# A change to a kernel

A Trainium2 kernel in raw Bass. Each change is traced through the code before it is run; then its result is given, and at the end why.

## The inputs

From the reference program:

~~~python
D_MODEL = 1024
BATCH = 1
SEQ = 1024
DEPTH = 1
DEC_BATCH = 8
DEC_SEQ = 1
PAST_LEN = 8192
PAGE_SIZE = 128
D_ATTN = D_MODEL // 2
D_CONV = D_MODEL // 2
N_HEADS = 8
HEAD_DIM = D_ATTN // N_HEADS
N_KV_HEADS = N_HEADS
N_IDX_HEADS = 8
IDX_DIM = 64
TOPK_MAX = 256
CONV_W = 31
N_BUCKETS = 32
MAX_DISTANCE = 128
Q_BLOCK = 128
EPS = 1e-6
D_IN_PROJ = 2 * D_ATTN + 2 * N_KV_HEADS * HEAD_DIM + N_IDX_HEADS * IDX_DIM + IDX_DIM + N_IDX_HEADS + 3 * D_CONV
kernel_name = "hymba_dsa_conformer_decode_step"
_drawn_inputs = setup_inputs
def setup_inputs(seed: int = 0) -> dict:
    key = jax.random.key(seed)
    ks = jax.random.split(key, 20)
    n_pages = PAST_LEN // PAGE_SIZE
    n_phys = (DEC_BATCH * n_pages * 5) // 4
    nrm = jax.random.normal
    f32 = jnp.float32
    x_prompt = nrm(ks[0], (BATCH, SEQ, D_MODEL), f32)
    x_sample = nrm(ks[1], (DEC_BATCH, DEC_SEQ, D_MODEL), f32)
    cache_k = nrm(ks[2], (DEPTH, n_phys, PAGE_SIZE, N_KV_HEADS, HEAD_DIM), f32)
    cache_v = nrm(ks[3], (DEPTH, n_phys, PAGE_SIZE, N_KV_HEADS, HEAD_DIM), f32)
    cache_k_idx = nrm(ks[4], (DEPTH, n_phys, PAGE_SIZE, IDX_DIM), f32)
    state_conv = 0.5 * nrm(ks[5], (DEPTH, DEC_BATCH, CONV_W - 1, D_CONV), f32)
    page_table = jax.random.permutation(ks[6], n_phys)[:DEC_BATCH * n_pages].reshape(DEC_BATCH, n_pages).astype(jnp.int32)
    rel_bias = 0.5 * nrm(ks[7], (N_BUCKETS, N_HEADS), f32)
    norm_g = 1.0 + 0.05 * nrm(ks[8], (DEPTH, D_MODEL), f32)
    w_in = nrm(ks[9], (DEPTH, D_MODEL, D_IN_PROJ), f32) * (D_MODEL ** -0.5)
    q_norm_g = 1.0 + 0.05 * nrm(ks[10], (DEPTH, HEAD_DIM), f32)
    k_norm_g = 1.0 + 0.05 * nrm(ks[11], (DEPTH, HEAD_DIM), f32)
    dw_w = nrm(ks[12], (DEPTH, CONV_W, D_CONV), f32) * (CONV_W ** -0.5)
    dw_b = 0.02 * nrm(ks[13], (DEPTH, D_CONV), f32)
    ln_g = 1.0 + 0.05 * nrm(ks[14], (DEPTH, D_CONV), f32)
    ln_b = 0.02 * nrm(ks[15], (DEPTH, D_CONV), f32)
    w_out = nrm(ks[16], (DEPTH, D_ATTN + D_CONV, D_MODEL), f32) * ((D_ATTN + D_CONV) ** -0.5)
    return {'x_prompt': x_prompt, 'x_sample': x_sample, 'cache_k': cache_k, 'cache_v': cache_v,
            'cache_k_idx': cache_k_idx, 'state_conv': state_conv, 'page_table': page_table,
            'rel_bias': rel_bias, 'norm_g': norm_g, 'w_in': w_in, 'q_norm_g': q_norm_g,
            'k_norm_g': k_norm_g, 'dw_w': dw_w, 'dw_b': dw_b, 'ln_g': ln_g, 'ln_b': ln_b,
            'w_out': w_out}
def setup_inputs(seed=0):
    import zlib
    import numpy as np
    out = dict(_drawn_inputs(seed))
    spreads = {}
    factors = {'rel_bias': 3.054, 'q_norm_g': 8.0, 'dw_b': 5.588, 'ln_g': 3.714, 'ln_b': 8.0}
    for name, (base, spread) in spreads.items():
        noise = np.random.default_rng([zlib.crc32(name.encode()), seed]).standard_normal(out[name].shape)
        drawn = base * np.exp(spread * noise) if base else spread * noise
        out[name] = jnp.asarray(drawn.astype(out[name].dtype))
    for name, factor in factors.items():
        out[name] = (out[name] * factor).astype(out[name].dtype)
    return out
~~~

## The kernel

This version passes the check below. Parts that the changes do not touch are left out, as marked.

~~~python
import concourse.bass as bass
from concourse import mybir
F32 = mybir.dt.float32
BF16 = mybir.dt.bfloat16
U16 = mybir.dt.uint16
U32 = mybir.dt.uint32
I32 = mybir.dt.int32
ALU = mybir.AluOpType
ACT = mybir.ActivationFunctionType
AXX = mybir.AxisListType.X
P = 128
D = 1024
KC = D // P
SEQ = 1024
NT = SEQ // P
NB = 8
ROWS = SEQ + NB
H = 8
HD = 64
DA = H * HD
TOPK = 256
PAST = 8192
PAGE = 128
# ... lines 24 to 26 left out
CW = 31
# ... lines 28 to 31 left out
BAND = 2 * P
FW = 3 * P
# ... lines 34 to 91 left out
class PsumPlan:
    def __init__(self, nc, units):
        self.units = units
        self.fs = {u: nc.alloc_semaphore(f"psum_full_{u}") for u in units}
        self.ds = {u: nc.alloc_semaphore(f"psum_drained_{u}") for u in units}
# ... lines 97 to 99 left out
        before = [(self.ds[u], self.n[u]) for u in self.units if self.n[u] and self.units[u] & self.units[unit]]
# ... lines 101 to 103 left out
    def full(self, tag):
        u, n = self.at[tag]
        return self.fs[u], n
    def drained(self, tag):
        u, n = self.at[tag]
        return self.ds[u], n
    def fill_sem(self, tag):
        return self.fs[self.at[tag][0]]
    def drain_sem(self, tag):
        return self.ds[self.at[tag][0]]
def build(nc, offs, x_prompt, x_sample, cache_k, cache_v, cache_ki, state_conv, page_table, rel_bias, norm_g,
# ... lines 115 to 117 left out
    scd = nc.dram_tensor("decode_scores", [NB * PAST], F32, kind="Internal").ap()
    tpd = nc.dram_tensor("bias_rows", [H, P * FW], F32, kind="Internal").ap()
# ... lines 120 to 129 left out
    def sb(name, shape, dt, off=None):
        return nc.alloc_sbuf_tensor_at(name, shape, dt, offset=region(nbytes(shape, dt)) if off is None else off)
# ... lines 132 to 134 left out
    rV = region(NT * 512 * 4)
# ... lines 136 to 138 left out
    rSC = region(4480 * 4)
    rKI = region(SEQ * 4)
    rTP = region(H * BAND * 4)
    rKV = region(8256)
# ... lines 143 to 153 left out
    qiT = sb("qiT", [P, 4, SEQ], F32, rQI)
# ... lines 155 to 157 left out
    kiN = sb("kiN", [P, NT, 2, HD], F32, rGC + 4096)
# ... lines 159 to 162 left out
    rows34 = sb("rows34", [CW + 3, 512], F32, rGC + 14080)
    kiS = sb("kiS", [NB, HD], F32, rGC + 16128)
# ... lines 165 to 167 left out
    mk = sb("mk", [P, 2, 512], F32, rGC + 8192)
    stN = sb("stN", [120, 2, 512], F32, rGC + 8192)
# ... lines 170 to 177 stand in the diff
    selnew = sb("selnew", [NB, P], F32, rSC + 1536)
    SC = sb("SC", [P, 4480], F32, rSC)
    kiT = sb("kiT", [P, SEQ], F32, rKI)
    TP = sb("TP", [P, H, BAND], F32, rTP)
    zN = sb("zN", [P, 2, 512], F32, rKV)
    nsq = sb("nsq", [P, 512], F32, rKV + 4096)
    ulast = sb("ulast", [CW - 1, 512], F32, rKV)
    unew = sb("unew", [NB, 512], F32, rKV + 4096)
    xs = sb("xs", [NB, D], F32, rKV)
    eqm = sb("eqm", [P, SEQ], BF16, rKV)
    junk = sb("junk", [P, SEQ], BF16, rKV + 4096)
# ... lines 189 to 207 left out
    def sk(name, shape, dt):
        o = kat[0]
        kat[0] += (nbytes(shape, dt) + 31) // 32 * 32
# ... lines 211 to 217 stand in the diff
    mcum = sb("mcum", [P, SEQ], U16, rQZ)
    rSD = region((SEG + 1) * 4)
# ... lines 220 to 226 left out
    ident = const("ident")
# ... lines 228 to 236 left out
    wI = sb("wI", [P, NT, 8], F32)
# ... lines 238 to 260 left out
    ix = sk("ix", [P, 8, 16], F32)
# ... lines 262 to 277 left out
    def sc(i):
        a = sum((j + 1) * P for j in range(2, i))
        return SC[:, a:a + (i + 1) * P]
    ps = nc.alloc_psum_tensor("ps", [P, 8, 512], F32)
# ... lines 282 to 284 left out
    plan = PsumPlan(nc, units)
    bank = {u: min(b) for u, b in units.items()}
    def pt(tag):
        return ps[:, bank[plan.at[tag][0]], :]
    def pair_of(tag, n):
        b = bank[plan.at[tag][0]]
        return ps[:, b:b + 2, :].rearrange("p b n -> p (b n)")[:, 0:n]
    sem = nc.alloc_semaphore
# ... lines 293 to 310 left out
    tp_out = sem("tp_out")
    tp_in = sem("tp_in")
# ... lines 313 to 316 left out
    ct_used = sem("ct_used")
    cleared = sem("cleared")
    qb_ready = sem("qb_ready")
    wb_ready = sem("wb_ready")
    snew_ready = sem("snew_ready")
# ... lines 322 to 328 stand in the diff
    cand_ready = sem("cand_ready")
    act_counted = sem("act_counted")
    pool_step = sem("pool_step")
# ... lines 332 to 335 left out
    u_done = sem("u_done")
# ... lines 337 to 358 left out
    ROW_GROUPS = ["qi", "v"]
    THIRD = ROWS // 3
    PIECES = 12
    QI_PIECES = [2, 5, 8, 11, 0, 1, 3, 4, 6, 7, 9, 10]
    def piece_rows(m):
        a = m % 3 * THIRD
# ... lines 365 to 371 stand in the diff
    DVE_BLOCKS = (5, 3)
    NA = len(ACT_BLOCKS)
    DVE_CHUNKS = [0, 1, 2, 3]
    NTAP = len(DVE_CHUNKS) * CW
# ... lines 376 to 379 left out
    V_AT = [42, 46, 50, 54]
    Y = [(t, half) for t in list(range(NT - 1, 0, -1)) + [NT, 0] for half in range(2)]
# ... lines 382 to 391 stand in the diff
    block.__enter__()
    @block.tensor
    def _(pe):
        seen = {}
        def wait(s, v):
            if seen.get(s.name, 0) < v:
                seen[s.name] = v
                pe.wait_ge(s, v)
        def begin(tag, unit):
            for s, v in plan.take(tag, unit):
                wait(s, v)
            return pt(tag)
        def mm(out, lhsT, rhs, start=True, stop=True):
            return nc.tensor.matmul(out, lhsT, rhs, start=start, stop=stop)
# ... lines 406 to 408 left out
        for t in range(NT):
            wait(x_normed, t + 1)
            for half in range(2):
# ... lines 412 to 414 left out
                last.then_inc(plan.fill_sem(("xt", t, half)), 1)
        wait(x_normed, NT + 1)
        o = begin(("xt", NT, 0), "b4")
        for k in range(KC):
            last = tr(o[:, k * NB:(k + 1) * NB], xs[:, k * P:(k + 1) * P], NB)
        last.then_inc(plan.fill_sem(("xt", NT, 0)), 1)
        wait(chan_in, 16 * 4)
        o = begin("chw", "b5")
        for c in range(4):
# ... lines 424 to 439 stand in the diff
            gi = ORDER.index(g)
            wait(w_in_sem[gi % 2], 16 * (gi // 2 + 1))
            c, a = m // 3, m % 3 * THIRD
            o = begin(("zt", g, m), f"b{ring[0] % 4}")
            ring[0] += 1
            for k in range(KC):
                last = mm(o[:, 0:THIRD], W[:, gi % 2, k, c * P:(c + 1) * P], xT[:, k, a:a + THIRD], k == 0, k == KC - 1)
            last.then_inc(plan.fill_sem(("zt", g, m)), 1)
        def back_to_rows(g):
            for m in range(2, PIECES, 3):
                wait(*plan.drained(("zt", g, m)))
# ... lines 451 to 454 left out
            last.then_inc(plan.fill_sem(("z", g, NT)), 1)
        def ki_transpose(t):
            wait(*plan.drained(("z", "kw", t)))
            o = begin(("kt", t), f"b{4 + t % 2}")
            tr(o[:, 0:P], kiN[:, t, :, :].rearrange("p a d -> p (a d)")).then_inc(plan.fill_sem(("kt", t)), 1)
# ... lines 460 to 466 left out
        mm(o[0:H, 0:FW], rb[0:NBK, 0:H], oneh[:, :]).then_inc(plan.fill_sem("tp"), 1)
        def last_rows(c):
            wait(u_done, 3 * c + 3)
            o = begin("cp", "b6") if c == 0 else pt("cp")
            last = tr(o[0:CW - 1, c * P:(c + 1) * P], uT[:, c, SEQ:SEQ + CW - 1])
            last.then_inc(plan.fill_sem("cp") if c == 3 else last_rows_read, 1)
# ... lines 473 to 478 left out
        def index_operands():
# ... lines 480 to 487 left out
            last.then_inc(plan.fill_sem("Qb"), 1)
            wait(wb_ready, 1)
            o = begin("Wb", "b5")
            mm(o[:, 0:16], wrep[:].rearrange("b a h -> b (a h)"), const("selpb", NB)).then_inc(plan.fill_sem("Wb"), 1)
        def own_score():
            wait(snew_ready, 1)
            o = begin("sn", "b6")
            mm(o[:, 0:1], selnew[:, :], sn[:, 8:9]).then_inc(plan.fill_sem("sn"), 1)
        for j, m in enumerate(QI_PIECES):
            transposed("qi", m)
            if j == 1:
                last_rows(3)
            if j == 4:
                back_to_rows("qi")
            if j == 5:
                wait(made["decode_u"], 1)
                o = begin("urow", "b7")
                for c in range(4):
                    last = tr(o[0:NB, c * P:(c + 1) * P], sT[:, 1, c, :])
# ... lines 507 to 514 stand in the diff
            o = begin(("dw", n), "b7")
# ... lines 516 to 522 stand in the diff
                src = ct[:, ch % 4].rearrange("p (j d c) -> p d j c", d=2, c=32)
# ... lines 524 to 551 stand in the diff
            transposed("gc", m)
        def equal_before():
            wait(made["equals_counted"], 1)
            o = begin("eqoff", "b6")
            mm(o[:, 0:1], const("strict"), dC[:, SEG:SEG + 1]).then_inc(plan.fill_sem("eqoff"), 1)
        def chosen_before():
            wait(made["chosen_counted"], 1)
            o = begin("off", "b7")
            mm(o[:, 0:1], const("strict"), dC[:, SEG:SEG + 1]).then_inc(plan.fill_sem("off"), 1)
        def rank_row(s):
# ... lines 562 to 565 left out
            mm(o[:, :], OH[r:r + 32, b % 2, tl * P:(tl + 1) * P], dM[r:r + 32, 0:SEG]).then_inc(plan.fill_sem(("gr", s)), 1)
        def rank_pages(q):
# ... lines 568 to 572 left out
            last.then_inc(plan.fill_sem(("pages", q)), 1)
        def norm_transpose(n):
# ... lines 575 to 581 left out
            last.then_inc(plan.fill_sem(("tr", g, t)), 1)
        def mean_of(tag, c_ap, n, unit, stat):
# ... lines 584 to 586 left out
            last.then_inc(plan.fill_sem((stat, tag)), 1)
        def sl(half):
            return slice(half * 512, (half + 1) * 512)
        def row_variances(half):
# ... lines 591 to 595 left out
            last.then_inc(plan.fill_sem(("vc", half)), 1)
        def spread_rows(half):
# ... lines 598 to 602 left out
            last.then_inc(plan.fill_sem(("rs", half)), 1)
        for n, (g, t) in enumerate(NORMED):
# ... lines 605 to 617 left out
            if n == 11:
                wait(taps_done, NTAP)
# ... lines 620 to 632 left out
        def scores(p):
# ... lines 634 to 638 left out
            L = (i + 1) * P
# ... lines 640 to 642 left out
            for a in range(0, L, 512):
                b = min(a + 512, L)
                for e in range(2):
                    r = slice(64 * e, 64 * e + 64)
                    last = mm(o[e][:, a:b], qT[r, h // 2, i * P:(i + 1) * P], kT[r, h // 2, a:b])
                    if b == L:
                        last.then_inc(plan.fill_sem(("S", 2 * p + e)), 1)
        def probs_transpose(n, grp):
# ... lines 651 to 655 left out
            last.then_inc(plan.fill_sem(("pt", n, grp)), 1)
# ... lines 657 to 748 left out
        def project(u, k, unit):
# ... lines 750 to 763 left out
            if k == KC - 1:
                last.then_inc(plan.fill_sem(("y", u)), 1)
# ... lines 766 to 787 left out
    def _(act):
        def copy(out, in_, tag, scale=1.0, func=ACT.Copy):
            act.wait_ge(*plan.full(tag))
            nc.scalar.activation(out, in_, func, scale=scale).then_inc(plan.drain_sem(tag), 1)
# ... lines 792 to 795 left out
        for t in range(NT + 1):
            act.wait_ge(x_in[t], 16)
            src = xn[:, t, :] if t < NT else xs[:, :]
# ... lines 799 to 801 left out
            nc.scalar.activation(sqj[0:n, :], src, ACT.Square, accum_out=ss[0:n, t:t + 1]).then_inc(x_sq, 1)
# ... lines 803 to 810 left out
        for t in range(NT + 1):
            tag = ("z", "kw", t)
            act.wait_ge(*plan.full(tag))
            if t < NT:
                nc.scalar.activation(kiN[:, t], pt(tag)[:, 0:HD].unsqueeze(1).broadcast_to([P, 2, HD]), ACT.Copy)
                nc.scalar.activation(wI[:, t, :], pt(tag)[:, HD:HD + 8], ACT.Copy, scale=8 ** -0.5).then_inc(plan.drain_sem(tag), 1)
            else:
                nc.scalar.activation(kiS[:, :], pt(tag)[0:NB, 0:HD], ACT.Copy)
                nc.scalar.activation(wS[:, :], pt(tag)[0:NB, HD:HD + 8], ACT.Copy, scale=8 ** -0.5).then_inc(plan.drain_sem(tag), 1)
# ... lines 820 to 823 left out
        def sample_row(g, func):
# ... lines 825 to 829 left out
            nc.scalar.activation(srow[:, :], pt(tag)[0:NB, :], func).then_inc(plan.drain_sem(tag), 1)
            act.wait_ge(*plan.drained(tag))
            nc.scalar.activation(ss[0:NB, 15:16], ss[0:NB, 14:15], ACT.Copy).then_inc(srow_done, 1)
# ... lines 833 to 839 left out
        for c in range(4):
# ... lines 841 to 843 left out
            for m in range(3 * c, 3 * c + 3):
                a, n = piece_rows(m)
                if m >= 2:
                    act.wait_ge(u_done, m - 1)
                piece_out("glua", m, glua_r[:, m % 2, 0:n], sT[:, 1], ACT.Copy)
        for j, m in enumerate(QI_PIECES):
            a, n = piece_rows(m)
            if j == 2:
                copy(ulast[:, :], pt("cp")[0:CW - 1, :], "cp")
            if j == 5:
                sample_row("qi", ACT.Copy)
            if j == 6:
                copy(unew[:, :], pt("urow")[0:NB, :], "urow")
            piece_out("qi", m, qiT[:, m // 3, a:a + n], sx, ACT.Copy)
        def scores_out(n):
            act.wait_ge(*plan.full(("dw", n)))
            if n >= 4:
                act.wait_ge(scd_out[n // 2 % 2], 64 * (n // 4))
            nc.scalar.activation(sc16[n // 2 % 2][:, :, n % 2, :], pt(("dw", n))[0:16, :].rearrange("p (j c) -> p c j", c=32),
# ... lines 863 to 868 stand in the diff
            act.wait_ge(drelu_done, n + 1)
            nc.scalar.activation(ss[0:NB, 15:16], ss[0:NB, 14:15], ACT.Copy).then_inc(plan.drain_sem(("ds", n)), 1)
            if n >= 1:
# ... lines 872 to 907 stand in the diff
                    copy(V[:, m, :], pt(("z", g, m)), ("z", g, m))
            if g == "ga":
                a, n = piece_rows(m)
                piece_out(g, m, gaT[:, m // 3, a:a + n], sT[:, 2], ACT.Silu)
# ... lines 912 to 918 stand in the diff
                s = sc(i)
                last = nc.scalar.activation(sgj[:, j, 0:s.shape[1]], s, ACT.Sign, bias=candn[:, j:j + 1].bitcast(F32),
                                            accum_out=acnt[:, j:j + 1])
            last.then_inc(act_counted, 1)
            while ev < evacuated_after(r):
                evacuate(*DURING_SEARCH[ev])
                ev += 1
        while ev < len(DURING_SEARCH):
            evacuate(*DURING_SEARCH[ev])
            ev += 1
        def norm_out(n):
            g, t = NORMED[n]
            if t < NT:
                dst = kT if g == "k" else qT
# ... lines 933 to 937 left out
                copy(dst[:, :, t * P:(t + 1) * P], pt(("tr", g, t)).rearrange("p (c n) -> p c n", c=4), ("tr", g, t),
                     scale=1.0 if g == "k" else -HD ** -0.5)
# ... lines 940 to 968 left out
        def exps(n):
            i, h = STEPS[n]
            L = (i + 1) * P
# ... lines 972 to 1007 left out
    def _(v):
        steps = [0]
        vec = nc.vector
# ... lines 1011 to 1036 left out
        for ch in range(8):
            last = vec.tensor_scalar(pidx[:, ch, :], pageF[:], 8.0, float(ch), ALU.mult, ALU.add)
# ... lines 1039 to 1041 left out
        link(vec.tensor_copy(PTf[:, 4:5], const("segbase")))
        v.wait_ge(*plan.drained(("z", "kw", NT)))
        vec.tensor_copy(wrep[:], wS[:, :].unsqueeze(1).broadcast_to([NB, 16, 8])).then_inc(wb_ready, 1)
# ... lines 1045 to 1052 stand in the diff
            for m in range(lo, hi):
                c, j = DVE_CHUNKS[m // CW], m % CW
                if m == 0:
                    v.wait_ge(uzero_done, 1)
                    v.wait_ge(*plan.drained("chw"))
                    v.wait_ge(ki_stored, 32)
                if j == 0:
                    v.wait_ge(u_done, 3 * c + 3)
                src = uT[:, c, j:j + SEQ]
                acc_ = ctmp[:, m // CW % 2, :]
                if j == 0:
                    ins = vec.tensor_scalar(acc_, src, chw[:, c, 0:1], chw[:, c, CW:CW + 1], ALU.mult, ALU.add)
                else:
                    v.wait_ge(taps_done, m)
                    if j == CW - 1:
                        if c < 3:
                            v.wait_ge(last_rows_read, c + 1)
                        else:
                            v.wait_ge(*plan.full("cp"))
                    ins = vec.scalar_tensor_tensor(conv[:, c, :] if j == CW - 1 else acc_, src, chw[:, c, j:j + 1], acc_, ALU.mult, ALU.add)
                ins.then_inc(taps_done, 1)
        taps(0, CW + 24)
# ... lines 1075 to 1081 stand in the diff
            src = pt("Qb")[r, 0:64].rearrange("p (d h a) -> p a d h", d=2, h=8)
            last = vec.tensor_copy(Qb[r, :, :, pb, :], src)
            if pb == 3:
                last.then_inc(plan.drain_sem("Qb"), 1)
# ... lines 1086 to 1090 left out
        vec.tensor_tensor(Wb[:].rearrange("p a b c -> p b a c"), pt("Wb")[:, 0:16].rearrange("p (b a) -> p b a", b=4).unsqueeze(3).broadcast_to([P, 4, 4, 4]),
                          const("maskw").rearrange("p (b c) -> p b c", b=4).unsqueeze(2).broadcast_to([P, 4, 4, 4]), ALU.mult).then_inc(plan.drain_sem("Wb"), 1)
# ... lines 1093 to 1095 left out
        link(vec.tensor_tensor(tmp, srow[:, :].rearrange("p (h d) -> p h d", h=H), kiS[:, :].unsqueeze(1).broadcast_to([NB, H, HD]), ALU.mult))
        link(vec.reduce_sum(sn[:, 0:8], tmp, AXX))
        link(vec.tensor_scalar(sn[:, 0:8], sn[:, 0:8], 0.0, HD ** -0.5, ALU.max, ALU.mult))
        link(vec.tensor_tensor(sn[:, 0:8], sn[:, 0:8], wS[:, :], ALU.mult))
# ... lines 1100 to 1119 stand in the diff
        link(vec.memset(c32[:].rearrange("p a b -> p (a b)"), 0.0))
        for i in range(2, NT):
            v.wait_ge(causal_done, i - 1)
        def count(op, against, first):
            for j in range(first, 7):
# ... lines 1125 to 1127 left out
                last = vec.tensor_scalar((eqm, junk)[j % 2][:, 0:s.shape[1]], s, against(j), 0.0, op, ALU.add,
# ... lines 1129 to 1173 left out
        def mask(j):
            s = rows[j]
            L = s.shape[1]
# ... lines 1177 to 1186 left out
        vec.tensor_tensor_scan(dC[:], dE[:], dE[:], 0.0, ALU.add, ALU.max).then_inc(made["equals_counted"], 1)
        def chosen():
            v.wait_ge(*plan.full("eqoff"))
            vec.tensor_tensor(dsc[:, 0:1], cnt[:, 6:7], pt("eqoff")[:, 0:1], ALU.subtract).then_inc(plan.drain_sem("eqoff"), 1)
# ... lines 1191 to 1193 left out
            vec.tensor_tensor_scan(dC[:], dM[:], dM[:], 0.0, ALU.add, ALU.max).then_inc(made["chosen_counted"], 1)
        pos = ix[:, 0, :]
        def ranks():
            v.wait_ge(*plan.full("off"))
            vec.tensor_copy(dsc[:, 1:2], pt("off")[:, 0:1]).then_inc(plan.drain_sem("off"), 1)
# ... lines 1199 to 1205 left out
        def positions(s):
# ... lines 1207 to 1210 left out
            vec.tensor_scalar(pv3[:].rearrange("p a b -> p (a b)"), pt(("gr", s)), const("rank")[:, tl:tl + 1], 0.0, ALU.is_le, ALU.add,
                              accum_out=pos[:, tl * 8 + b:tl * 8 + b + 1]).then_inc(plan.drain_sem(("gr", s)), 1)
        def pages(q):
            tag = ("pages", q)
            v.wait_ge(*plan.full(tag))
            vec.tensor_copy(ptr[:].rearrange("p (t b) c -> p b t c", t=2)[:, 2 * q:2 * q + 2],
                            pt(tag)[:, 0:20].rearrange("p (b t c) -> p b t c", b=2, t=2)).then_inc(plan.drain_sem(tag), 1)
# ... lines 1218 to 1246 left out
        def norm(n):
# ... lines 1248 to 1265 left out
            dst = zq[:, :].rearrange("p (h d) -> p h d", h=H) if (g, t) == ("q", NT) else o
# ... lines 1267 to 1316 left out
        def decode_piece(n):
# ... lines 1318 to 1360 left out
            if n == AT["logits"]:
                vec.scalar_tensor_tensor(LG[:].rearrange("p t b h -> p (t b h)"), LG[:].rearrange("p t b h -> p (t b h)"), HD ** -0.5,
                                         LB[:].rearrange("p t b h -> p (t b h)"), ALU.mult, ALU.add).then_inc(made["logits"], 1)
            if n == AT["own_flag"] + 1:
                v.wait_ge(*plan.full("isn"))
                vec.tensor_copy(s64[:, 0:1], pt("isn")[0:64, 0:1]).then_inc(plan.drain_sem("isn"), 1)
            if n == AT["own_logit"]:
                v.wait_ge(*plan.full("ln"))
                v.wait_ge(*plan.drained("isn"))
                vec.tensor_tensor(s64[:, 16:24], pt("ln")[0:64, 0:8], const("i64h", 64), ALU.mult).then_inc(plan.drain_sem("ln"), 1)
# ... lines 1371 to 1373 left out
            if n == AT["rows"]:
                v.wait_ge(*plan.full("lt"))
                vec.tensor_copy(LT[:, :], pt("lt")[0:64, 0:TOPK]).then_inc(plan.drain_sem("lt"), 1)
# ... lines 1377 to 1389 left out
            if n == AT["own_value"]:
                v.wait_ge(*plan.full("pn"))
                vec.tensor_copy(pn8[:, 8:16], pt("pn")[0:NB, 0:8]).then_inc(plan.drain_sem("pn"), 1)
                v.wait_ge(*plan.drained("pn"))
                vr = zsr[:, 2, :].rearrange("p (h d) -> p h d", h=H)
                vec.tensor_tensor(vr, vr, pn8[:, 8:16].unsqueeze(2).broadcast_to([NB, H, HD]), ALU.mult).then_inc(made["own_value"], 1)
            if n in (V_AT[1] + 1, V_AT[3] + 1):
# ... lines 1397 to 1399 left out
                vec.tensor_tensor(mk[:, half, :].rearrange("p (h d) -> p h d", h=H), pt(("pv", half)).rearrange("p (h d) -> p h d", h=H),
                                  const("head").unsqueeze(2).broadcast_to([P, H, HD]), ALU.mult).then_inc(plan.drain_sem(("pv", half)), 1)
                v.wait_ge(*plan.drained(("pv", half)))
                vec.memset(dsc[:, 4:5], 0.0).then_inc(made["row_masked"], 1)
            if n == AT["mix"] + 1:
                v.wait_ge(*plan.full("mixa"))
                vec.tensor_tensor(mixS[:, 0:4, :].rearrange("p c b -> p (c b)"), pt("mixa")[:, 0:32], sT[:, 2].rearrange("p c b -> p (c b)"),
                                  ALU.mult).then_inc(plan.drain_sem("mixa"), 1)
# ... lines 1408 to 1410 left out
        def attn_out(j):
# ... lines 1412 to 1414 left out
            vec.tensor_tensor(g, g, pt(("rr", i)).rearrange("p (c n) -> p c n", c=4), ALU.mult).then_inc(plan.drain_sem(("rr", i)), 1)
            v.wait_ge(*plan.full(("o", i)))
            v.wait_ge(*plan.drained(("rr", i)))
            vec.tensor_tensor(qT[:, :, i * P:(i + 1) * P], g, pt(("o", i)).rearrange("p (c n) -> p c n", c=4), ALU.mult).then_inc(plan.drain_sem(("o", i)), 1)
            v.wait_ge(*plan.drained(("o", i)))
            vec.memset(dsc[:, 3:4], 0.0).then_inc(at_ready, 1)
        def scale_rows(half):
            c_ap = half_of(conv, half)
            v.wait_ge(*plan.full(("rs", half)))
            vec.tensor_tensor(c_ap, c_ap, pt(("rs", half)).unsqueeze(1).broadcast_to([P, 4, 512]), ALU.mult) \
                .then_inc(plan.drain_sem(("rs", half)), 1)
            v.wait_ge(*plan.drained(("rs", half)))
            vec.memset(dsc[:, 6:7], 0.0).then_inc(lnn, 1)
        def residual(u):
# ... lines 1429 to 1432 left out
            vec.tensor_tensor(resid[u % 2][0:r, :], resid[u % 2][0:r, :], pt(("y", u))[0:r, :], ALU.add).then_inc(plan.drain_sem(("y", u)), 1)
        for m in range(PIECES - 4, PIECES):
            v.wait_ge(*plan.drained(("zt", "gc", m)))
        v.wait_ge(zn_out[0], zn_stored(16))
        v.wait_ge(zn_out[1], zn_stored(17))
        v.wait_ge(tp_in, 16)
        def minimum(n):
            i, h = STEPS[n]
            L = (i + 1) * P
# ... lines 1442 to 1453 left out
            vec.tensor_tensor_reduce(out=Pm[:, n % 3, 0:L], in0=s, in1=m, scale=1.0, scalar=3.0e38, op0=ALU.add, op1=ALU.min,
                                     accum_out=mn[:, n % 4:n % 4 + 1]).then_inc(plan.drain_sem(("S", n)), 1)
# ... lines 1456 to 1471 left out
        for u in range(sum(1 for a in Y_ADD if a < len(STEPS)), len(Y)):
            residual(u)
# ... lines 1474 to 1480 stand in the diff
        def load_cached(n):
            for ch in range(4 * n, 4 * n + 4):
# ... lines 1483 to 1486 left out
                else:
                    g.wait_ge(ct_ready, ch - 3)
                pool.indirect_dma_start(out=cin[:, ch % 4, :], out_offset=None, in_=pages_ap,
                                        in_offset=bass.IndirectOffsetOnAxis(ap=pidx[:, ch % 8, ch // 8:ch // 8 + 1], axis=0),
                                        bounds_check=NPHYS * 8 - 1, oob_is_err=False).then_inc(cin_in[ch % 4], 16)
# ... lines 1492 to 1497 left out
        for m in range(PIECES):
            a, n = piece_rows(m)
            g.wait_ge(*plan.drained(("zt", "glua", m)))
            g.wait_ge(*plan.drained(("zt", "glub", m)))
            d = uT[:, m // 3, CW - 1 + a:CW - 1 + a + n]
            pool.tensor_tensor(d, d, glua_r[:, m % 2, 0:n], ALU.mult).then_inc(u_done, 1)
        g.wait_ge(u_done, PIECES)
        for n in range(2, 8):
# ... lines 1506 to 1516 stand in the diff
        def fetch(src, col, dst, done):
            pool.indirect_dma_start(out=dst, out_offset=None, in_=src.rearrange("a n k h d -> (a n k) (h d)"),
                                    in_offset=bass.IndirectOffsetOnAxis(ap=idx[:, col:col + 1], axis=0),
                                    bounds_check=NPHYS * PAGE - 1, oob_is_err=False).then_inc(done, 16)
# ... lines 1521 to 1541 left out
    def _(sp):
        nstore = [0]
        def keep(dst, src):
            sp.dma_start(dst, src).then_inc(store, 16)
# ... lines 1546 to 1550 left out
        sp.dma_start(gqB[:, 0, :], kg[0:1, :].broadcast_to([P, HD])).then_inc(small_in, 16)
        sp.dma_start(gqB[:, 1, :], qg[0:1, :].broadcast_to([P, HD])).then_inc(small_in, 16)
        sp.dma_start(oneh[:, :], consts[0:NBK, offs["onehot"][0]:offs["onehot"][0] + FW]).then_inc(small_in, 16)
# ... lines 1554 to 1558 left out
        for j, src in enumerate((dw_w[0], dw_b, ln_g, ln_b)):
            dst = rows34[0:CW, :] if j == 0 else rows34[CW + j - 1:CW + j, :]
            sp.dma_start(dst, src).then_inc(chan_in, 16)
        def load_w(gi):
            g = ORDER[gi]
            a, n = COLS[g]
            if gi >= 2:
                before = ORDER[gi - 2]
                sp.wait_ge(*plan.full(("zt", before, QI_PIECES[-1] if before == "qi" else PIECES - 1) if before in TRANSPOSED else ("z", before, NT)))
# ... lines 1568 to 1574 left out
            sp.wait_ge(*plan.drained(("z", "kw", t)))
        sp.dma_start(ki_p[0, 0].rearrange("(t p) d -> p t d", p=P), kiN[:, :, 0, :]).then_inc(ki_stored, 16)
        sp.dma_start(ki_s[0, :, 0, :], kiS[:, :]).then_inc(ki_stored, 16)
# ... lines 1578 to 1585 stand in the diff
        sp.wait_ge(*plan.drained("urow"))
        sp.dma_start(conv_s[0, :, CW - 2, :], unew[:, :]).then_inc(un_out, 16)
        load_w(4)
        for n in range(1, 8, 2):
# ... lines 1590 to 1592 left out
            for pb in range(4):
                row = 2 * pair + pb // 2
                dst = bass.AP(scd.tensor, row * PAST + (pb % 2) * 32 * PAGE, [[16, 4], [64, 64], [1, 16]])
                sp.dma_start(dst, sc16[pair % 2][4 * pb:4 * pb + 4].rearrange("p c f j -> p (c f) j")).then_inc(scd_out[pair % 2], 16)
        sp.wait_ge(scd_out[0], 128)
# ... lines 1598 to 1603 stand in the diff
        sp.wait_ge(srow_done, 2)
        sp.dma_start(v_s[0, :, 0].rearrange("b h d -> b (h d)"), srow[:, :]).then_inc(srow_out, 16)
        load_w(6)
# ... lines 1607 to 1611 left out
        for n, (g, t) in enumerate(NORMED):
            if g == "k":
                sp.wait_ge(zn_ready, n + 1)
                src = zN[0:P if t < NT else NB, n % 2, :]
                if t < NT:
                    dst = k_p[0, 0, t * P:(t + 1) * P].rearrange("t h d -> t (h d)")
                else:
                    dst = k_s[0, :, 0].rearrange("b h d -> b (h d)")
                sp.dma_start(dst, src).then_inc(zn_out[n % 2], 16)
# ... lines 1621 to 1641 left out
        for u, (t, half) in enumerate(Y):
# ... lines 1643 to 1645 left out
            dst = y_p[0, t * P:(t + 1) * P, cs] if t < NT else y_s[:, 0, cs]
            sp.dma_start(dst, resid[u % 2][0:r, :]).then_inc(y_out[u % 2], 16)
# ... lines 1648 to 1676 left out
~~~

## The check

Each version is built for the chip and then run in the instruction-level simulator with its race detector on. The run must end, and the outputs must be finite and agree with the reference within bounds. A version can fail by a data race, a semaphore race, a deadlock, NaN or inf, wrong values, a read of memory that it has not written, or a refusal by the build. The simulator fills memory that was never written with NaN and refuses most reads of bytes that still belong to an earlier tile. The race detector takes semaphore waits and drains, with what follows from them, as order. Queue order serves between TensorE's matmuls and transposes, except in the row-tile case below; on another engine it does not order a compute instruction's write after an earlier compute instruction's read, whatever the distance. It also counts as data races, when nothing orders them, two engines on one PSUM bank and 32-partition quadrant, reads included; two matmuls from different row tiles of one tiling mode into one bank and quadrant; and two Pool instructions in which different Q7 cores both read or both write the same 16 partitions, the cores being counted from each operand's start partition. A wait on an engine's compute instruction covers its earlier compute instructions. Most reads of SBUF or PSUM bytes last written under another tensor's name are refused, padding included.

## Change 1, to the kernel above

~~~diff
--- before.py
+++ after.py
@@ -170,8 +170,8 @@
     stT = sb("stT", [P, 4, 240], F32, rGC + 12288)
     tprow = sb("tprow", [H, FW], F32, rV)
     sqj = sb("sqj", [P, D], F32, rV + 12288)
-    relu = sb("relu", [P, 2, 1024], F32, rV)
-    sc16 = [sb("sc16a", [16, 32, 2, 16], F32, rKV), sb("sc16b", [16, 32, 2, 16], F32, rV + 8192)]
+    relu = sb("relu", [P, 4, 512], F32, rTP)
+    sc16 = [sb("sc16a", [16, 32, 2, 16], F32, rKV), sb("sc16b", [16, 32, 2, 16], F32, rSC + 12800)]
     uT = sb("uT", [P, 4, CW - 1 + SEQ], F32, rU)
     conv = uT[:, :, CW - 1:CW - 1 + SEQ]
     oneh = sb("oneh", [NBK, FW], F32, rSC)
@@ -211,7 +211,6 @@
         assert kat[0] <= rKI + SEQ * 4
         return sb(name, shape, dt, o)
     rQZ = region(4 * P * 4)
-    qz = sb("qz", [P, 2, 2, P], F32, rQZ)
     resid = [sb("resid0", [P, 512], F32, rQZ), sb("resid1", [P, 512], F32, rKV + 6144)]
     vrow = sb("vrow", [P, 512], F32, rSC + 12800)
     vslot = [KVr[:, 0, :], KVr[:, 1, :], KVr[:, 2, :], vrow[:, :]]
@@ -322,7 +321,6 @@
     drelu_done = sem("drelu_done")
     scd_out = [sem(f"scd_out{i}") for i in range(2)]
     sd_in = sem("sd_in")
-    qz_ready = sem("qz_ready")
     relu_used = sem("relu_used")
     causal_done = sem("causal_done")
     masks_done = sem("masks_done")
@@ -365,7 +363,18 @@
         return a, min(THIRD, SEQ - a)
     RANKED = [(b, tl) for tl in range(2) for par in range(2) for b in range(par, NB, 2)]
     STEPS = [(i, h) for i in range(NT - 1, -1, -1) for h in range(H)]
-    INDEX_STEPS = [(i, h) for i in range(2, NT) for h in range(H)]
+    CHUNKS = [(i, hp, a) for i in range(2, NT) for hp in range(H // 2) for a in range(0, (i + 1) * P, 512)]
+    def width(n):
+        i, hp, a = CHUNKS[n]
+        return min(512, (i + 1) * P - a)
+    FIRST_SLOT, SLOTS = 2, NT + 1
+    def chunks_in(s):
+        k, n = s - FIRST_SLOT, SLOTS - FIRST_SLOT
+        return range(max(k, 0) * len(CHUNKS) // n, max(k + 1, 0) * len(CHUNKS) // n)
+    def halves(s):
+        c = chunks_in(s)
+        return c[:len(c) // 2], c[len(c) // 2:]
+    EVACUATED_EARLY = NT + 1
     DURING_SEARCH = [("v", m) for m in range(9)] + [("ga", m) for m in range(PIECES)] + [("gc", m) for m in range(PIECES)]
     BITS = 31
     ACT_BLOCKS = (7, 6, 4, 2)
@@ -382,10 +391,8 @@
     YEARLY = 8
     Y_FROM, Y_RATE = 34, 2
     Y_ADD = [Y_FROM + (8 * u + 7) // Y_RATE + 1 for u in range(YEARLY)]
-    def cached_before(n):
-        return min(8, (n + 1) // 5)
     def evacuated_after(r):
-        return min(len(DURING_SEARCH), (r + 1) * 33 // 32)
+        return min(len(DURING_SEARCH), EVACUATED_EARLY + r + 1)
     def zn_stored(n):
         return 16 * sum(1 for j in range(n % 2, n + 1, 2) if NORMED[j][0] == "k")
     block = nc.Block()
@@ -424,16 +431,18 @@
             last = tr(o[:, c * (CW + 3):(c + 1) * (CW + 3)], rows34[:, c * P:(c + 1) * P], CW + 3)
         last.then_inc(plan.fill_sem("chw"), 1)
         ring = [0]
-        def natural(g, t):
+        def natural(g, t, banks=4, between=None):
             gi = ORDER.index(g)
             n = COLS[g][1]
             wait(w_in_sem[gi % 2], 16 * (gi // 2 + 1))
             for half in range(2 if t < NT else 1):
                 wait(*plan.drained(("xt", t, half)))
             rows = P if t < NT else NB
-            o = begin(("z", g, t), f"b{ring[0] % 4}")
+            o = begin(("z", g, t), f"b{ring[0] % banks}")
             ring[0] += 1
             for k in range(KC):
+                if between and k == KC // 2:
+                    between()
                 last = mm(o[0:rows, 0:n], xT[:, k, t * P:t * P + rows], W[:, gi % 2, k, 0:n], k == 0, k == KC - 1)
             last.then_inc(plan.fill_sem(("z", g, t)), 1)
         def transposed(g, m):
@@ -507,8 +516,6 @@
                 last.then_inc(plan.fill_sem("urow"), 1)
             if j == 6:
                 index_operands()
-            if j == 9:
-                own_score()
         def weigh(n):
             wait(drelu_done, n + 1)
             wait(*plan.drained("Wb"))
@@ -516,7 +523,7 @@
             mm(o[0:16, :], Wb[:, n // 2].rearrange("p a b -> p (a b)"), drelu[:, n % 2, :]).then_inc(plan.fill_sem(("dw", n)), 1)
         def cached(n):
             wait(qb_ready, 1)
-            o = begin(("ds", n), f"b{4 + n % 2}")
+            o = begin(("ds", n), "b6")
             for g in range(4):
                 ch = n * 4 + g
                 wait(ct_ready, ch + 1)
@@ -524,28 +531,34 @@
                 for db in range(2):
                     last = mm(o[32 * g:32 * g + 32, :], Qb[:, n // 2, db].rearrange("p a h -> p (a h)"), src[:, db],
                               db == 0, db == 1)
-                last.then_inc(ct_used, 1)
-            nc.tensor.matmul(ps[0:1, 6, 0:1], ident[0:1, 0:1], ident[0:1, 0:1], start=True, stop=True) \
-                .then_inc(plan.fill_sem(("ds", n)), 1)
+                last.then_inc(ct_used if g < 3 else plan.fill_sem(("ds", n)), 1)
             if n >= 1:
                 weigh(n - 1)
             if n == 7:
                 weigh(7)
-        done = 0
-        for n, (i, h) in enumerate(INDEX_STEPS):
-            wait(qz_ready, n + 1)
-            begin(("ix", i, h), ("SA", "SB")[n % 2])
-            L = (i + 1) * P
-            o = pair_of(("ix", i, h), L)
-            for a in range(0, L, 512):
-                b = min(a + 512, L)
-                last = mm(o[:, a:b], qz[:, h % 2, n // 2 % 2, :], kiT[:, a:b])
-            last.then_inc(plan.fill_sem(("ix", i, h)), 1)
-            while done < cached_before(n):
-                cached(done)
-                done += 1
-        for t in range(NT + 1):
-            natural("v", t)
+        def index_scores(n):
+            i, hp, a = CHUNKS[n]
+            for m in range(PIECES):
+                wait(*plan.drained(("zt", "qi", m)))
+            for t in range(i + 1):
+                wait(*plan.drained(("kt", t)))
+            for e in range(2):
+                begin(("ix", n, e), f"b{2 + 2 * (n % 2) + e}")
+            for e in range(2):
+                r = slice(64 * e, 64 * e + 64)
+                mm(pt(("ix", n, e))[:, 0:width(n)], qiT[r, hp, i * P:(i + 1) * P], kiT[r, a:a + width(n)]).then_inc(plan.fill_sem(("ix", n, e)), 1)
+        for s in range(SLOTS):
+            one, two = halves(s)
+            def between():
+                for n in one:
+                    index_scores(n)
+            natural("v", s, 2, between)
+            for n in two:
+                index_scores(n)
+            if s == 1:
+                own_score()
+            if s >= 1:
+                cached(s - 1)
         for m in range(PIECES):
             transposed("ga", m)
         for m in range(PIECES):
@@ -863,6 +876,7 @@
                                  ACT.Copy).then_inc(plan.drain_sem(("dw", n)), 1)
         def cached_out(n):
             act.wait_ge(*plan.full(("ds", n)))
+            act.wait_ge(ct_used, 3 * (n + 1))
             if n >= 2:
                 act.wait_ge(*plan.full(("dw", n - 2)))
             nc.scalar.activation(drelu[:, n % 2, :], pt(("ds", n)), ACT.Relu, scale=HD ** -0.5).then_inc(drelu_done, 1)
@@ -872,36 +886,19 @@
                 scores_out(n - 1)
             if n == 7:
                 scores_out(7)
-        def index_query(n):
-            i, h = INDEX_STEPS[n]
-            r = 64 * (h % 2)
-            if n >= 4:
-                act.wait_ge(*plan.full(("ix",) + INDEX_STEPS[n - 4]))
-            nc.scalar.activation(qz[r:r + 64, h % 2, n // 2 % 2, :], qiT[r:r + 64, h // 2, i * P:(i + 1) * P], ACT.Copy).then_inc(qz_ready, 1)
-        done = 0
-        act.wait_ge(pool_step, 1)
-        for m in QI_PIECES[-4:]:
-            act.wait_ge(*plan.drained(("zt", "qi", m)))
-        for n in range(4):
-            index_query(n)
-        act.wait_ge(tp_out, 16)
-        for n, (i, h) in enumerate(INDEX_STEPS):
-            tag = ("ix", i, h)
-            L = (i + 1) * P
-            act.wait_ge(*plan.full(tag))
-            if n >= 2:
-                act.wait_ge(relu_used, n - 1)
-            nc.scalar.activation(relu[:, n % 2, 0:L], pair_of(tag, L), ACT.Relu, scale=HD ** -0.5).then_inc(plan.drain_sem(tag), 1)
-            if n + 4 < len(INDEX_STEPS):
-                index_query(n + 4)
-            while done < cached_before(n):
-                cached_out(done)
-                done += 1
+        def index_relu(n):
+            for e in range(2):
+                tag = ("ix", n, e)
+                u = 2 * n + e
+                act.wait_ge(*plan.full(tag))
+                if u >= 4:
+                    act.wait_ge(relu_used, u - 3)
+                nc.scalar.activation(relu[:, u % 4, 0:width(n)], pt(tag)[:, 0:width(n)], ACT.Relu, scale=HD ** -0.5).then_inc(plan.drain_sem(tag), 1)
         def evacuate(g, m):
             if g == "v":
                 if m == 0:
-                    act.wait_ge(relu_used, len(INDEX_STEPS))
-                    act.wait_ge(scd_out[1], 128)
+                    act.wait_ge(tp_out, 16)
+                    act.wait_ge(u_done, PIECES)
                 if m == NT:
                     sample_row(g, ACT.Copy)
                 else:
@@ -912,7 +909,13 @@
             if g == "gc":
                 a, n = piece_rows(m)
                 piece_out(g, m, gcT[:, m // 3, a:a + n], sT[:, 3], ACT.Silu)
-        ev = 0
+        for s in range(SLOTS):
+            for n in chunks_in(s):
+                index_relu(n)
+            if s >= 1:
+                cached_out(s - 1)
+            evacuate("v", s)
+        ev = EVACUATED_EARLY
         for r in range(BITS + 1):
             act.wait_ge(cand_ready, r + 1)
             for j, i in enumerate(ACT_BLOCKS):
@@ -1045,8 +1048,10 @@
         def cached_turn(n):
             for ch in range(4 * n, 4 * n + 4):
                 v.wait_ge(cin_in[ch % 4], 16 * (ch // 4 + 1))
-                if ch >= 4:
-                    v.wait_ge(ct_used, ch - 3)
+                if ch >= 4 and ch % 4 < 3:
+                    v.wait_ge(ct_used, 3 * (n - 1) + ch % 4 + 1)
+                elif ch >= 4:
+                    v.wait_ge(*plan.full(("ds", n - 1)))
                 vec.transpose(ct[:, ch % 4, :], cin[:, ch % 4, :]).then_inc(ct_ready, 1)
         cached_turn(0)
         def taps(lo, hi):
@@ -1075,7 +1080,7 @@
         for g in ("glub", "glua"):
             v.wait_ge(*plan.drained(("zt", g, PIECES - 1)))
         vec.tensor_tensor(sT[:, 1], sT[:, 1], sT[:, 0], ALU.mult).then_inc(made["decode_u"], 1)
-        taps(CW + 24, NTAP - 12)
+        taps(CW + 24, NTAP)
         v.wait_ge(*plan.full("Qb"))
         for pb in range(4):
             r = slice(32 * pb, 32 * pb + 32)
@@ -1100,20 +1105,24 @@
         vec.reduce_sum(sn[:, 8:9], sn[:, 0:8], AXX).then_inc(snew_ready, 1)
         v.wait_ge(*plan.full("sn"))
         vec.tensor_tensor(SD[:, SEG:SEG + 1], pt("sn")[:, 0:1], const("negcol"), ALU.add).then_inc(plan.drain_sem("sn"), 1)
-        taps(NTAP - 12, NTAP)
-        done = 0
-        for n, (i, h) in enumerate(INDEX_STEPS):
-            L = (i + 1) * P
-            v.wait_ge(*plan.drained(("ix", i, h)))
-            if h == 0:
-                vec.tensor_scalar(sc(i), relu[:, n % 2, 0:L], wI[:, i, h:h + 1], None, ALU.mult).then_inc(relu_used, 1)
-            else:
-                v.wait_ge(relu_used, n)
-                vec.scalar_tensor_tensor(sc(i), relu[:, n % 2, 0:L], wI[:, i, h:h + 1], sc(i), ALU.mult, ALU.add).then_inc(relu_used, 1)
-            while done < cached_before(n):
-                done += 1
-                if done < 8:
-                    cached_turn(done)
+        def weighted(n):
+            i, hp, a = CHUNKS[n]
+            if (i, hp, a) == (NT - 1, 0, 0):
+                v.wait_ge(scd_out[1], 128)
+            for e in range(2):
+                u, h = 2 * n + e, 2 * hp + e
+                src, dst = relu[:, u % 4, 0:width(n)], sc(i)[:, a:a + width(n)]
+                v.wait_ge(*plan.drained(("ix", n, e)))
+                if h == 0:
+                    vec.tensor_scalar(dst, src, wI[:, i, 0:1], None, ALU.mult).then_inc(relu_used, 1)
+                else:
+                    v.wait_ge(relu_used, u)
+                    vec.scalar_tensor_tensor(dst, src, wI[:, i, h:h + 1], dst, ALU.mult, ALU.add).then_inc(relu_used, 1)
+        for s in range(SLOTS):
+            for n in chunks_in(s):
+                weighted(n)
+            if 1 <= s < 8:
+                cached_turn(s)
         rows = [sc(i) for i in ACT_BLOCKS + DVE_BLOCKS] + [SD[:, :]]
         v.wait_ge(sd_in, 16)
         v.wait_ge(un_out, 16)
@@ -1474,7 +1483,6 @@
     @block.gpsimd
     def _(g):
         pool = nc.gpsimd
-        pool.memset(qz[:].rearrange("p a b n -> p (a b n)"), 0.0).then_inc(pool_step, 1)
         pool.memset(uT[:, :, 0:CW - 1], 0.0).then_inc(uzero_done, 1)
         g.wait_ge(pidx_ready, 1)
         pages_ap = cache_ki.rearrange("a n (c k) d -> (a n c) (k d)", c=8)
@@ -1506,11 +1514,11 @@
             load_cached(n)
         loaded(8)
         pool.memset(cmask, 0.0).then_inc(pool_step, 1)
-        g.wait_ge(pool_step, 2)
+        g.wait_ge(pool_step, 1)
         pool.affine_select(out=cmask[:, P:2 * P], in_=cmask[:, P:2 * P], compare_op=ALU.is_ge, fill=-MASKED, base=0,
                            pattern=[[-1, P]], channel_multiplier=1).then_inc(pool_step, 1)
         for i in range(2, NT):
-            g.wait_ge(relu_used, (i - 1) * H)
+            g.wait_ge(relu_used, 2 * sum(1 for x in CHUNKS if x[0] <= i))
             d = sc(i)[:, i * P:(i + 1) * P]
             pool.affine_select(out=d, in_=d, compare_op=ALU.is_ge, fill=NEG, base=0, pattern=[[-1, P]],
                                channel_multiplier=1).then_inc(causal_done, 1)
@@ -1578,8 +1586,6 @@
         load_w(2)
         sp.wait_ge(*plan.drained("tp"))
         sp.dma_start(tpd.rearrange("h (p x) -> h p x", p=P), tprow[:, :].unsqueeze(1).broadcast_to([H, P, FW])).then_inc(tp_out, 16)
-        sp.wait_ge(tp_out, 16)
-        sp.dma_start(TP[:], bass.AP(tpd.tensor, P - 1, [[FW - 1, P], [P * FW, H], [1, BAND]])).then_inc(tp_in, 16)
         load_w(3)
         sp.wait_ge(*plan.drained("cp"))
         sp.dma_start(conv_p[0, 0], ulast[:, :]).then_inc(ul_out, 16)
@@ -1598,6 +1604,9 @@
         sp.wait_ge(scd_out[1], 128)
         sp.dma_start(SD[:, 0:SEG], scd.rearrange("(p n) -> p n", n=SEG)).then_inc(sd_in, 16)
         load_w(5)
+        sp.wait_ge(relu_used, 2 * len(CHUNKS))
+        sp.wait_ge(tp_out, 16)
+        sp.dma_start(TP[:], bass.AP(tpd.tensor, P - 1, [[FW - 1, P], [P * FW, H], [1, BAND]])).then_inc(tp_in, 16)
         for t in range(NT):
             sp.wait_ge(*plan.drained(("z", "v", t)))
             keep(v_p[0, 0, t * P:(t + 1) * P].rearrange("t h d -> t (h d)"), V[:, t, :])
~~~

### Trace

1. Hunks in order.
   - `relu` becomes [P,4,512] at rTP; `sc16b` moves to rSC + 12800.
   - `qz` and `qz_ready` go.
   - `INDEX_STEPS` becomes `CHUNKS`, with `width`, `chunks_in`, `halves` and `EVACUATED_EARLY`; `cached_before` goes.
   - PE: `natural` takes `banks` and `between`; `own_score` moves to slot 1; the taps end before the own-score part on DVE; `("ds", n)` uses b6 and its fourth group carries the fill; `index_scores` uses banks 2 to 5.
   - ACT: a second wait in `cached_out`, a new `index_relu`, and v evacuated per slot.
   - DVE: new `ct_used` counts, `weighted` with a wait on `scd_out[1]`, and `cached_turn` per slot.
   - Pool: no `qz` memset, and `pool_step` counts are one lower.
   - SP: the TP load moves after the last `relu_used`.

2. Space and aliases. `relu` is 4·512·4 = 8192 bytes, and rTP is 8·256·4 = 8192, so it fits. The TP load waits `relu_used` at `2 * len(CHUNKS)` and `tp_out`, so relu's readers finish before TP lands. `sc16b` is 32·2·16·4 = 4096 bytes, rSC + 12800 to 16896. `sc(7)` starts at element 384+512+640+768+896 = 3200, byte 12800, and ends at 4224, byte 16896. The two coincide exactly. The line `if (i, hp, a) == (NT - 1, 0, 0): v.wait_ge(scd_out[1], 128)` closes the overlap as a race. Whether that wait can be met belongs to step 7.

3. V and its old neighbours. `tprow` lies at the start of rV, and V row block 0 overwrites it. `evacuate("v", 0)` waits `tp_out` 16, so the DMA has read it. `selnew` lies at rSC + 1536, inside `sc(3)`. DVE waits `plan.full("sn")` before the first `weighted`, so PE has read it. PE reaches `own_score` in slot 1, and `chunks_in(0)` and `chunks_in(1)` are both empty, so no chunk drain stands before it. That order is satisfiable.

4. PSUM. In `index_scores` even n takes b2 and b3, odd n takes b4 and b5. The e = 0 and e = 1 matmuls are different row tiles but in different banks, which the Trainium skill's PSUM page requires. `natural("v")` uses b0 and b1, so an accumulation left half open during `between` shares no bank with the chunks. Its `first_mm` bits are therefore untouched. `ds` is in b6 and `dw` in b7. `begin` goes through `plan.take`, which gathers drains of overlapping units.

5. Cached counters. Three groups per turn increment `ct_used`. For turn 1, chunks 4, 5, 6 wait 1, 2, 3, and chunk 7 waits the fill of `("ds", 0)`. For turn 7 the values are 19, 20, 21, then the fill of `("ds", 6)`. Each names the matmul that read the same ct slot. ACT waits both the fill and `3 * (n + 1)`. The next turn cannot refill b6 before ACT drains it. These counts agree.

6. Relu ring. u runs over four slots; ACT waits `relu_used` at u − 3, which is the release of use u − 4. DVE in turn waits the drain and, for h > 0, `relu_used` at u before it rereads `dst`. Pool's causal wait is 8 for i = 2 and 16 for i = 3, the number of uses finished. Printed `pool_step` waits match the removed memset; consumers in left-out lines cannot be checked.

7. Does the wait from step 2 come before or after what it needs? The count of CHUNKS is 4 head pairs times column chunks: i = 2 gives 4, i = 3 gives 4, and i = 4, 5, 6, 7 give 8 each. The total is 40, and (7, 0, 0) is chunk 4+4+8+8+8 = 32. With `FIRST_SLOT, SLOTS = 2, NT + 1` there are 9 − 2 = 7 loaded slots. The bounds k·40//7 are 0, 5, 11, 17, 22, 28, 34, 40. Slot 2 holds 0 to 4, slot 5 holds 17 to 21, slot 7 holds 28 to 33, slot 8 holds 34 to 39. Chunk 32 thus falls in slot 7.

8. What raises `scd_out[1]` to 128? SP stores four DMAs of 16 per pair into `scd_out[pair % 2]`, 64 per pair. SP's loop has n = 1, 3, 5, 7, and `scores_out` fills `sc16[n // 2 % 2]`, so the second buffer serves pairs 1 and 3. Pair 1 gives 64, and 128 needs pair 3, whose data are `scores_out(6)` and `scores_out(7)`. ACT runs `scores_out(7)` only under `if n == 7` in `cached_out(7)`, in slot 8, after `plan.full(("ds", 7))`.

9. What fills `("ds", 7)`? PE's `cached(7)` waits `ct_ready` up to ch + 1 = 32. Those increments come from DVE's `cached_turn(7)`, chunks 28 to 31. In the DVE slot loop, all `weighted(n)` of the slot come first and then `if 1 <= s < 8: cached_turn(s)`. So `cached_turn(7)` is queued in slot 7 behind `weighted(32)`. DVE is in order, and `weighted(32)` holds it at `scd_out[1]` ≥ 128 while the count can only reach 64.

10. Could another path supply the missing 64 before that? Even `scores_out(6)` comes in `cached_out(7)`, so pair 3 has no earlier producer. The two index half-loops on PE do not help: after at most four relu slots ACT stops at `relu_used`, and the chain stays closed. The cycle is DVE `weighted(32)` → SP store of pair 3 → ACT `scores_out(7)` → PE `cached(7)` → DVE `cached_turn(7)`, behind `weighted(32)`. SP's waits before that store add nothing that could break it.

11. Earlier slots for comparison. In slot 2, ACT needs `("ds", 1)`, fed by `cached_turn(1)` of slot 1, and v2's bank was freed by `evacuate("v", 0)`. In slot 6 the same pattern holds with `cached_turn(5)`. `scores_out(4)` and `scores_out(5)` need `scd_out[0]` at 64 from pair 0, already possible. `scores_out(6)` needs `scd_out[1]` at 64 from pair 1. Everything up to slot 7 can proceed, so no earlier stop appears.

12. Weighing: the printed lines yield no race, bad operand or unwritten read before slot 7. The cycle is independent of timing and is met on every schedule. The forecast is that the run stalls with DVE at the first chunk of i = 7.

Verdict before the run: it deadlocks (chance of passing: 3 in 100).

### Result

The version deadlocked.

~~~text
DeadlockException: Deadlock detected!
simulate(): machine quiescent with 6 timeline(s) still parked — deadlock:
  Core 0: DVE waits for SP, SP waits for ACT, ACT waits for DVE.
  Core 0: DVE is stuck at I-4996 (EventSemaphore, just before kernel.py:1117): scd_out1 (Sem164) is 64 and must be >= 128. SP I-7916 (DMACopy, kernel.py:1602) would add 16, but comes 1 instruction after I-7915, where SP is stuck; 3 more instructions would add to it.
  Core 0: SP is stuck at I-7915 (EventSemaphore, just before kernel.py:1602): psum_drained_b7 (Sem117) is 7 and must be >= 8. ACT I-3562 (Activation, kernel.py:875) would add 1, but comes 27 instructions after I-3520, where ACT is stuck; 33 more instructions would add to it.
  Core 0: ACT is stuck at I-3520 (Activation, kernel.py:896): relu_used (Sem166) is 64 and must be >= 65. DVE I-4997 (TensorScalarPtr, kernel.py:1117) would add 1, but comes 1 instruction after I-4996, where DVE is stuck; 15 more instructions would add to it.
  Core 0: PE is stuck at I-1121 (EventSemaphore, just before kernel.py:412): psum_drained_b2 (Sem112) is 32 and must be >= 33. ACT I-3520 (Activation, kernel.py:896) would add 1, but ACT is stuck at it; 30 more instructions would add to it.
  Core 0: PL is stuck at I-7724 (RegisterMove, just before kernel.py:1523): relu_used (Sem166) is 64 and must be >= 80. DVE I-4997 (TensorScalarPtr, kernel.py:1117) would add 1, but comes 1 instruction after I-4996, where DVE is stuck; 15 more instructions would add to it.
~~~

## Trying a fix

Steps 7 to 10 found this cycle: DVE waits at `scd_out1` 64 for 128, SP at `psum_drained_b7` 7 for 8, ACT at `relu_used` 64 for 65. A repair must queue chunk 32 onward behind cached turn 7 on PE, ACT and DVE alike.

~~~diff
--- before.py
+++ after.py
@@ -369,7 +369,8 @@
         return min(512, (i + 1) * P - a)
     FIRST_SLOT, SLOTS = 2, NT + 1
+    EARLY = sum(1 for x in CHUNKS if x[0] < NT - 1)
     def chunks_in(s):
         k, n = s - FIRST_SLOT, SLOTS - FIRST_SLOT
-        return range(max(k, 0) * len(CHUNKS) // n, max(k + 1, 0) * len(CHUNKS) // n)
+        return range(max(k, 0) * EARLY // n, max(k + 1, 0) * EARLY // n)
     def halves(s):
         c = chunks_in(s)
@@ -560,4 +561,6 @@
             if s >= 1:
                 cached(s - 1)
+        for n in range(EARLY, len(CHUNKS)):
+            index_scores(n)
         for m in range(PIECES):
             transposed("ga", m)
@@ -916,4 +919,6 @@
                 cached_out(s - 1)
             evacuate("v", s)
+        for n in range(EARLY, len(CHUNKS)):
+            index_relu(n)
         ev = EVACUATED_EARLY
         for r in range(BITS + 1):
@@ -1124,4 +1129,6 @@
             if 1 <= s < 8:
                 cached_turn(s)
+        for n in range(EARLY, len(CHUNKS)):
+            weighted(n)
         rows = [sc(i) for i in ACT_BLOCKS + DVE_BLOCKS] + [SD[:, :]]
         v.wait_ge(sd_in, 16)
~~~

Slots 2 to 8 now share chunks 0 to 31, and 32 to 39 follow on all three engines. DVE queues `cached_turn(7)` and ACT `scores_out(7)` before them, so SP can bring `scd_out[1]` to 128. Chunk order, bank parity and the total of 80 on `relu_used` stay. The remaining risk is an alias or a `pool_step` wait in left-out lines that the deadlock hid; the printed waits favour a pass. Chance of passing: 83 in 100.

The patched version passed the check.

The run confirms that the cycle is gone and that no further fault hid behind it; the patched version was not run on a chip. It cures the fault: the wait and the buffer's place stay. "must queue chunk 32 onward" behind turn 7 on all three is too strong: PE and ACT could take chunks 32 and 33 earlier. The i = 7 chunks are no longer interleaved with `natural("v")`.

## Why change 1 failed

The deciding rule comes from the code: a queue held at a wait cannot issue the later instruction that the wait depends on. Before the change `sc16b` lay at rV + 8192, outside SC, and ACT waited for its last stores, `scd_out[1]` at 128, only after the index loop, with all eight cached turns already issued. By that code a chip would hang too; not run.

The trace in hindsight. The forecast was right. Steps 7 to 10 decided it and hold.

Step 10 spells the ring through PE and `cached_turn(7)`; the message reports the shorter one through ACT's `relu_used`, which step 10 names only in passing. Both are in the code.

Step 4 misnames the bits: `first_mm` is a matmul's flag, and the bits that it clears and that must stay untouched are `has_written`. The `plan.take` argument in step 4 rests partly on left-out lines, as does SP's wait before the stores in step 10; the message shows the latter as a wait on b7's drains. The doubt of step 6 about `pool_step` consumers in left-out lines did not turn into a fault: the patched version passed with them as they stand.

To carry over. When a buffer is moved under another and a wait guards the overlap, trace what raises that semaphore to its value through every engine, and check that no link of it is issued later on the waiting engine's own queue or behind a ring slot which that engine frees only after the wait.
